# A change to a kernel

A Trainium2 kernel in Tile. Each change is traced through the code before it is run; then its result is given, and at the end why.

## The inputs

From the reference program:

~~~python
D_MODEL = 2048
BATCH = 1
SEQ = 512
DEPTH = 1
DEC_BATCH = 8
DEC_SEQ = 1
PAST_LEN = 256
PAGE_SIZE = 128
M_HEADS = 4
M_DK = 128
M_DV = 256
F_HEADS = 8
F_DH = 128
D_FF = 5632
CONV_W = 3
CHUNK = 128
Q_BLOCK = 128
NORM_EPS = 1e-6
M_QK = M_HEADS * M_DK
M_V = M_HEADS * M_DV
F_W = F_HEADS * F_DH
SPLIT_SIZES = (M_QK, M_QK, M_V, M_V, M_HEADS, M_HEADS, F_W, F_W, F_W, F_HEADS, D_MODEL, D_MODEL)
SPLIT_POINTS = tuple(sum(SPLIT_SIZES[:i + 1]) for i in range(len(SPLIT_SIZES) - 1))
P_IN = sum(SPLIT_SIZES)
IDX_M_FORGET = 5
IDX_F_FORGET = 9
kernel_name = 'hybrid_mlstm_fox_convffn_adaln_step'
~~~

The reference program's inputs, by name, type and shape:

~~~text
x_prompt: float32 [1, 512, 2048]
x_sample: float32 [8, 1, 2048]
c_prompt: float32 [1, 2048]
c_sample: float32 [8, 2048]
cache_k: float32 [1, 20, 128, 8, 128]
cache_v: float32 [1, 20, 128, 8, 128]
cache_logf: float32 [1, 20, 128, 8]
page_table: int32 [8, 2]
state_C: float32 [1, 8, 4, 256, 128]
state_n: float32 [1, 8, 4, 128]
state_m: float32 [1, 8, 4]
state_conv: float32 [1, 8, 2, 5632]
w_ada: float32 [1, 2048, 12288]
b_ada: float32 [1, 12288]
norm1_w: float32 [1, 2048]
w_in: float32 [1, 2048, 10256]
b_in: float32 [1, 10256]
m_hnorm_w: float32 [1, 1024]
f_qnorm_w: float32 [1, 128]
f_knorm_w: float32 [1, 128]
w_proj_a: float32 [1, 1024, 2048]
w_proj_b: float32 [1, 1024, 2048]
w_out: float32 [1, 2048, 2048]
norm2_w: float32 [1, 2048]
w_ffn_in: float32 [1, 2048, 11264]
conv_w: float32 [1, 3, 5632]
conv_b: float32 [1, 5632]
w_ffn_out: float32 [1, 5632, 2048]
~~~

## The kernel

This version passes the check below. Parts that the changes do not touch are left out, as marked.

~~~python
from contextlib import ExitStack
import numpy as np
import concourse.bass as bass
import concourse.tile as tile
from concourse import mybir
from concourse._compat import with_exitstack
from concourse.masks import make_identity
F32 = mybir.dt.float32
F32R = mybir.dt.float32r
BF16 = mybir.dt.bfloat16
I32 = mybir.dt.int32
AF = mybir.ActivationFunctionType
# ... lines 13 to 16 left out
KC = DM // P
# ... lines 18 to 23 left out
FH = 8
DK = 128
DFF = 5632
KF = DFF // P
# ... lines 28 to 51 left out
def tile_hybrid_step(ctx: ExitStack, tc: tile.TileContext, I, O):
# ... lines 53 to 95 left out
    xs = [st("x") for _ in range(KC)]
# ... lines 97 to 120 left out
    sel = mconst([P, FH], "sel", F32R)
    V.tensor_tensor(sel, ident[:, :FH], ident[:, 32:32 + FH], op=ALU.add)
# ... lines 123 to 137 left out
    def on(f, *a):
        return lambda: f(*a)
# ... lines 140 to 250 left out
    def run_pairs(units, late, start=-2):
        loads = {1: ((0, 0),), 2: ((1, 0), (1, 1)), 5: ((0, 1),)}
        for t in range(start, 7 * len(units) + 5):
            u, r = divmod(t, 7)
            now, nxt = (units[v] if 0 <= v < len(units) else None for v in (u, u + 1))
            for d in (2, 1):
                if 0 <= u - d < len(units):
                    units[u - d].after(r + 7 * d)
# ... lines 259 to 267 left out
            for d in (2, 1):
                if 0 <= u - d < len(units):
                    units[u - d].then(r + 7 * d)
# ... lines 271 to 299 left out
    def sums_r(parts):
        ps = [mm_ps("ms") for _ in range(2)]
# ... lines 302 to 335 left out
    class First:
# ... lines 337 to 386 left out
        def steps(self, c0, n):
            return [lambda s=s: self.part(c0, n, s) for s in range(KC // 2)] + [on(self.sums, n), on(self.finish, c0, n)]
    def ada_steps(which):
# ... lines 390 to 401 left out
        return [on(part, k) for k in range(0, KC, 2)] + [lambda: ada_store(which, box[1])]
# ... lines 403 to 421 left out
    groups = [(c0, j0, min(m, NPRE - j0)) for c0, _ in phases for j0 in range(0, NPRE, m)]
    raws = []
    def load_group(*js):
        if groups:
# ... lines 426 to 433 left out
            return on(rows, js[0], m) if js else None
# ... lines 435 to 576 left out
    for i, (c0, n) in enumerate(phases):
        todo = {j: [] for j in range(NPRE)}
        def put(j, f, *a):
            todo[j].append(on(f, *a))
# ... lines 581 to 641 left out
        for j in range(NPRE):
            for _ in range(visits.get(j, 0)):
                steps.pop(0)()
            for _ in range(PRE_STEPS):
# ... lines 646 to 711 left out
    lfg = mconst([P, NS * NPG, FH], "lfg")
# ... lines 713 to 715 left out
    acc, gt, _ = w_in("gates")
# ... lines 717 to 744 left out
    lfx = mconst([FH, NS], "lfx")
# ... lines 746 to 755 left out
    def g_cumsum():
# ... lines 757 to 777 left out
        nf = st("nf")[:FH, :SEQ]
        S.mul(nf, psf[32:40, :], -1.0)
        R["nF"] = rows_r(nf, FH)
# ... lines 781 to 798 left out
        for hh in range(MH):
# ... lines 800 to 818 left out
        hh = H.i
# ... lines 820 to 826 left out
        H.masks = nmb, dg
    def m_decay(H):
        hh = H.i
        nmb, dg = H.masks
        H.masks = None
        H.we = tiny("we")
        S.activation(H.we[:, :NB], aT[:, :, hh], AF.Exp, bias=nmb[:, SEQ - 1:SEQ])
        H.dts = []
# ... lines 835 to 862 left out
        H.pr = tiny("pr")
# ... lines 864 to 866 left out
        hh = H.i
# ... lines 868 to 870 left out
        H.ssc = ssc = tiny("ssc")
        H.sden = sden = tiny("sden")
# ... lines 873 to 899 left out
        hh = H.i
        Db, Ib = scb[:, hh, 0], scb[:, hh, 1]
        dv = tiny("dv")
        H.cq = cq = tiny("cq")
# ... lines 904 to 933 left out
        H.rd = rd = st("rd")
# ... lines 935 to 956 left out
        H.kt = st("kt")
# ... lines 958 to 966 left out
        H.kt = H.vt = None
    def m_tokens(H):
# ... lines 969 to 976 left out
        sq = [pt("sq") for _ in range(2)]
# ... lines 978 to 980 left out
        H.sq = parts_r(sq[0], V)
    def m_out(H, follows):
        between = [on(m_masks, follows), on(m_decay, follows)] if follows else ()
        r = rsqrt(sums_r(H.sq), 1.0 / 256, add=H.rd, between=between)
        H.rd = None
# ... lines 986 to 998 left out
    mheads = [Head() for _ in range(MH)]
    for hh, H in enumerate(mheads):
        H.i, H.vt, H.hm, H.v, H.o = hh, [], [], [], []
        H.q = m_proj("q")
        H.k = m_proj("k")
        if hh == 0:
            bg += [on(m_masks, H), on(m_decay, H)]
        else:
            bg += [None, None]
        bg += [on(m_rows, H), None, None, None]
        for j in range(NB):
            bg += [on(m_scores, H, j), None]
        bg += [on(m_dots, H)]
        H.v = [m_proj("v"), m_proj("v")]
        bg += [None, on(m_values, H, 0), on(m_values, H, 1), on(m_states, H), None, on(m_den, H), None, on(m_bound, H),
               on(m_keys, H), None, None, None, on(m_num, H, 0), None, on(m_num, H, 1), None, on(m_state, H)]
        H.o = [m_proj("o"), m_proj("o")]
        follows = mheads[hh + 1] if hh + 1 < MH else None
        bg += [None] * 9 + [on(m_tokens, H)] + [None] * 6 + [on(m_out, H, follows)]
    H = mheads = follows = None
# ... lines 1019 to 1032 left out
    hX = {n: [None] * 8 for n in range(1, 8)}
    for i in range(8):
        (ah, al), (bh, bl) = h[i], h[8 + i]
        hX[1][i], hX[2][i], hX[3][i] = (ah[:, :HN], al[:, :HN]), (bh[:, :HN], bl[:, :HN]), (bh[:, HN:N], bl[:, HN:N])
    dxf = dp.tile([16, P, 528], F32R, tag="dxf", name="dxf")
    def h_sums(i):
        u = [pt("hu") for _ in range(2)]
# ... lines 1040 to 1046 left out
        for n, f in ((5, b11), (6, b22), (7, b12), (4, b21)):
            t = st("hf", F32R) if n in (5, 6) else pt("hf", F32R)
            hX[n][i] = hi, lo = parts_of(t)
# ... lines 1050 to 1056 left out
    class GatePair(Pair):
        def __init__(self, gates):
            self.gates = gates
            super().__init__([I["w_in"][49 + g] for g in gates], hX, ORDER)
# ... lines 1061 to 1096 left out
    dv = dram([FH, P, N], "dv")
    class ValuePair(GatePair):
        def __init__(self, heads):
            self.heads = heads
            self.chunks = [25 + 3 * hh + 2 for hh in heads]
            Pair.__init__(self, [I["w_in"][i] for i in self.chunks], hX, ORDER)
        def out(self, e):
            hh = self.heads[e]
# ... lines 1105 to 1124 left out
    dqk = dram([2, FH, P, N], "dqk")
# ... lines 1126 to 1132 left out
    class QueryPair(GatePair):
        def __init__(self, hh):
            self.hh = hh
            self.chunks = [25 + 3 * hh, 25 + 3 * hh + 1]
            self.sq, self.parts = {}, {}
            Pair.__init__(self, [I["w_in"][i] for i in self.chunks], hX, ORDER)
        def after(self, r):
            b = [col(C_BIN + i - 1) for i in self.chunks]
            if r == 7:
                self.t = [pt("fq"), pt("fk")]
                S.activation(self.t[1][:, :HN], self.x, AF.Identity, bias=b[1], scale=-1.0)
            if r == 8:
                S.activation(self.t[1][:, HN:N], self.tt[:, HN:N], AF.Identity, bias=b[1], scale=-1.0)
                S.activation(self.t[0][:, :HN], self.tt[:, :HN], AF.Identity, bias=b[0])
                S.activation(self.t[0][:, HN:N], self.tg[:, :HN], AF.Identity, bias=b[0])
                self.tt = self.tg = None
        def then(self, r):
            for what, e in {8: ((self.square, 0),), 9: ((self.cast, 0), (self.square, 1)), 10: ((self.cast, 1),),
                            11: ((self.sums, 0),), 12: ((self.sums, 1),)}.get(r, ()):
                what(e)
        def square(self, e):
            self.sq[e] = pt("sq")
            S.activation(self.sq[e][:, :N], self.t[e][:, :N], AF.Square)
            G.dma_start(dqk[e, self.hh], self.t[e][:, :N])
            self.t[e] = None
        def cast(self, e):
            sq = self.sq.pop(e)
            self.parts[e] = hi, lo = pt("hi", F32R), pt("lo", F32R)
            S.copy(hi[:, :N], sq[:, :N])
            V.tensor_tensor(lo[:, :N], sq[:, :N], hi[:, :N].bitcast(F32), op=ALU.subtract)
        def sums(self, e):
            v = pt("rv")
            for p, a, b in sums_r(self.parts.pop(e)):
                S.copy(v[:1, a:b], p[:1])
            G.dma_start(dss[e, self.hh:self.hh + 1], v[:1, :N])
    def root_load():
        root["v"] = v = pt("rv")
        nc.sync.dma_start(v[:, :65], dss.rearrange("e h n -> (e h n)").rearrange("(p c) -> p c", p=P))
    def root_make():
        v, r, u = root.pop("v")[:, :65], pt("rr")[:, :65], pt("rt")[:, :65]
        V.tensor_scalar(v, v, 1.0 / DK, EPS, op0=ALU.mult, op1=ALU.add)
        log_exp()
        S.activation(r, v, AF.Ln)
        S.activation(r, r, AF.Exp, scale=-0.5)
        S.activation(u, r, AF.Square, scale=0.5 ** 0.5)
        V.tensor_tensor(u, u, v, op=ALU.mult)
        V.scalar_tensor_tensor(r, u, 1.5, r, op0=ALU.subtract, op1=ALU.mult)
        G.dma_start(drr.rearrange("e h n -> (e h n)").rearrange("(p c) -> p c", p=P), r)
    def rows_load():
        root["x"], root["r"] = pt("xr"), pt("rb")
        for e in range(2):
            o = slice(e * 64, e * 64 + 64)
            nc.sync.dma_start(root["x"][:, o].rearrange("p (h n) -> p h n", h=FH),
                              dqk[e, :, :, SEQ:N].rearrange("h p n -> p h n"))
            nc.sync.dma_start(root["r"][:, o].rearrange("p (h n) -> p h n", h=FH),
                              drr[e, :, SEQ:N].partition_broadcast(P))
    def rows_make():
        x, r = root.pop("x"), root.pop("r")
        V.tensor_tensor(x[:, :128], x[:, :128], r[:, :128], op=ALU.mult)
        for t, e, w in ((qS, 0, qwc), (kS, 1, nkw)):
            for g in range(2):
                o = e * 64 + g * 32
                V.tensor_scalar(t[:, g].rearrange("p b h -> p h b"),
                                x[:, o:o + 32].rearrange("p (h b) -> p h b", h=4), w, None, op0=ALU.mult)
    dqf = dram([2, NS, 4 * P], "dqf")
    def s_rows(e):
        ps = mm_ps("qSt")
        T.transpose(ps[:32, :P], qS[:, e].rearrange("p b h -> p (b h)"), ident)
        qrow = pt("qrow")
        V.tensor_copy(qrow[:32, :P], ps[:32, :P])
        nc.sync.dma_start(dqf[e].rearrange("b (h d) -> (b h) d", h=4), qrow[:32, :P])
    def s_load(i):
        e, b = divmod(i, NS)
        qb = pt("qb")
        nc.sync.dma_start(qb[:, :512], dqf[e, b].partition_broadcast(P))
        kps = [pt("kp") for _ in range(NPG)]
        W.k[i] = qb, kps
        for g, kp in enumerate(kps):
            gather(kp[:, :512], I["cache_k"], idx_h[e][:, b * NPG + g:b * NPG + g + 1])
    MV = Ordered(tc, nc.vector)
    class Pages:
        pass
    W = Pages()
    W.v, W.k = {}, {}
    root = {}
    dss, drr = dram([2, FH, N], "dss"), dram([2, FH, N], "drr")
    def f_load(H):
        H.q, H.k, H.rq, H.rk, H.v = (st("fi") for _ in range(5))
        for t, src in ((H.q, dqk[0, H.i]), (H.rq, drr[0, H.i].partition_broadcast(P)), (H.k, dqk[1, H.i]),
                       (H.rk, drr[1, H.i].partition_broadcast(P)), (H.v, dv[H.i])):
            nc.sync.dma_start(t[:, :N], src)
    def f_norm(H):
        for t, w, r in ((H.q, qwc, H.rq), (H.k, nkw, H.rk)):
            MV.scalar_tensor_tensor(t[:, :N], t[:, :N], w, r[:, :N], op0=ALU.mult, op1=ALU.mult)
        G.dma_start(O["kT"][:, H.i, :], H.k[:, :N])
        H.rq = H.rk = None
    heads = []
    for hh in range(FH):
        H = Head()
        H.i, H.p, H.pt, H.fs, H.sm, H.tp = hh, [], {}, {}, {}, {}
        heads.append(H)
    H = None
    gates = list(range(NG, KC + NB2))
    others = [GatePair(gates[2 * i:2 * i + 2]) for i in range(len(gates) // 2)]
# ... lines 1237 to 1243 stand in the diff
        late_ada[k] = [wraw(I["w_ada"][k * P:(k + 1) * P, SH2 * DM + e * 1024:SH2 * DM + (e + 1) * 1024])
                       for e in range(2)]
    def late_product(k):
        if k == 0:
            late_ada["ps"] = mm_ps("adp")
        raw = late_ada.pop(k)
        ada_mm(late_ada["ps"], [(k, raw[g // 2][:, g % 2 * 512:(g % 2 + 1) * 512], k == 0, k == KC - 1)
                                for g in range(4)], False)
        if k == KC - 1:
# ... lines 1253 to 1262 stand in the diff
    for j in range(KC):
        if j == KC - 3:
            early = {c: wraw(I["w_pa"][c]) for c in range(j, KC)}
        if j == KC - 2:
            units[0].load((1, 0), (1, 1))
        if j == KC - 1:
            units[0].load((0, 0), (0, 1))
        acc = dense(I["w_pa"][j], ya, "pa", raw=early.pop(j, None))
        if j == KC - 1:
            with tc.high_priority():
                units[0].ahead(-2)
                units[0].ahead(-1)
        if j < NG:
            t = sgs[j]
            V.tensor_tensor(z2(t), acc, z2(t), op=ALU.mult)
        else:
            t = pt("pao")
            S.copy(z2(t), acc)
        G.dma_start(dmg[j], t[:, :N])
        if j % 2 == 0 and j < KC - 2:
            h_sums(j // 2)
        if j == KC - 3:
            h_sums(KC // 2 - 1)
    assert not pending
    ya = sgs = t = None
    T, V, S = (Ordered(tc, e) for e in (T, V, S))
    for n in (7, 4):
        for i in range(8):
            t = st("hf", F32R)
            G.dma_start(t[:, :N], dxf[i + 8 * (n == 4)][:, :N])
            hX[n][i] = parts_of(t)
    run_pairs(units, late_steps, 0)
    hX = units = t = None
    T, V, S = nc.tensor, nc.vector, nc.scalar
    ups = st("ups")
    G.memset(ups[:, :P], 1.0)
    G.affine_select(ups[:, :P], ups[:, :P], pattern=[[-1, P]], compare_op=ALU.is_gt, fill=0.0,
                    base=0, channel_multiplier=1)
    lfd = mconst([FH, NS, FH], "lfd")
    V.tensor_tensor(lfd, lfx.unsqueeze(2).to_broadcast([FH, NS, FH]),
                    ident[:FH, :FH].unsqueeze(1).to_broadcast([FH, NS, FH]), op=ALU.mult)
    lg4 = lfg.rearrange("p (b g) h -> p g b h", g=NPG)
    psb = mm_ps("sbias")
    o0 = psb[:, 0:64].rearrange("p (b h) -> p b h", b=NS)
    o1 = psb[:, 64:128].rearrange("p (b h) -> p b h", b=NS)
    T.matmul(o0, ups[:, :P], lg4[:, 0], start=True, stop=False)
    T.matmul(o0, ones, lg4[:, 1], start=False, stop=False)
    T.matmul(o0, ones[:FH, :], lfd, start=False, stop=True)
    T.matmul(o1, ups[:, :P], lg4[:, 1], start=True, stop=False)
    T.matmul(o1, ones[:FH, :], lfd, start=False, stop=True)
    sbias = mconst([P, NPG, NS, FH], "sbias", tag="m0")
    V.tensor_copy(sbias, psb[:, :128].rearrange("p (g b h) -> p g b h", g=NPG, b=NS))
    vS = mconst([P, FH, NS], "vS")
    nc.sync.dma_start(vS, dv[:, :, SEQ:N].rearrange("h p n -> p h n"))
    yf = []
    log_exp()
    def highs(src, name, n):
        hi, lo = st(name + "h", F32R), st(name + "l", F32R)
        S.copy(hi[:, :n], src[:, :n])
        return hi, lo
    def lows(parts, src, n):
        hi, lo = parts
        MV.tensor_tensor(lo[:, :n], src[:, :n], hi[:, :n].bitcast(F32), op=ALU.subtract)
    def f_split(H):
        H.qr, H.kr = highs(H.q, "fq", SEQ), highs(H.k, "fk", SEQ)
    def f_split_low(H):
        lows(H.qr, H.q, SEQ)
        lows(H.kr, H.k, SEQ)
    def f_values(H):
        H.ps = ps = mm_ps("vtp")
        for j in range(NB):
            T.transpose(ps[:, j * P:(j + 1) * P], H.v[:, j * P:(j + 1) * P], ident)
        H.vt = highs(ps, "fv", 3 * P)
        H.last = st("last")
        S.copy(H.last[:, :P], ps[:, 3 * P:])
        H.v = None
    def f_values_low(H):
        lows(H.vt, H.ps, 3 * P)
        H.ps = None
    def f_forget(H):
        psb = spread(R["nF"], H.i, "nFb")
        H.nf = st("nfb")
# ... lines 1345 to 1353 left out
        H.fs[i] = ps
# ... lines 1355 to 1363 left out
        H.sm[i] = sm
# ... lines 1365 to 1377 left out
        H.pt[j] = highs(ps, "fp", w)
        H.tp[j] = ps
# ... lines 1380 to 1394 left out
        H.vt = H.last = H.y = None
    sc = mconst([P, NPG, NS, FH], "sc", tag="m1")
    pp = st("pp")
    yS = mconst([P, NS, FH], "yS")
    def s_scores(i):
        e, b = divmod(i, NS)
        qb, kps = W.k.pop(i)
        for g, kp in enumerate(kps):
            MV.tensor_tensor(kp[:, :512], kp[:, :512], qb[:, :512], op=ALU.mult)
            MV.tensor_reduce(sc[:, g, b, e * 4:e * 4 + 4], kp[:, :512].rearrange("p (h d) -> p h d", h=4),
                            axis=AX.X, op=ALU.add)
    def s_bias():
        MV.tensor_tensor(sc, sc, sbias, op=ALU.add)
    def s_turn():
        pqk = pt("pqk")[:, :64]
        MV.tensor_tensor(pqk.rearrange("p (b e h) -> p e b h", b=NS, e=2), qS, kS, op=ALU.mult)
        W.ps = ps = mm_ps("sS")
        for g in range(NPG):
            T.transpose(ps[:64, g * P:(g + 1) * P], sc[:, g].rearrange("p b h -> p (b h)"), ident)
        T.matmul(ps[:64, 256:257], pqk, ones[:, 0:1], start=True, stop=True)
    def s_max():
        ps = W.ps
        W.sm = sm = tiny("smx")
        MV.tensor_reduce(sm[:64, 0:1], ps[:64, :257], axis=AX.X, op=ALU.max)
        MV.tensor_scalar(sm[:64, 0:1], sm[:64, 0:1], -1.0, None, op0=ALU.mult)
        S.activation(pp[:64, :257], ps[:64, :257], AF.Exp, bias=sm[:64, 0:1], accum_out=sm[:64, 1:2])
        W.ps = None
    def s_scale():
        sm = W.sm
        MV.reciprocal(sm[:64, 1:2], sm[:64, 1:2])
        MV.tensor_scalar(pp[:64, :257], pp[:64, :257], sm[:64, 1:2], None, op0=ALU.mult)
        W.sm = None
    def s_weights():
        W.ps = ps = mm_ps("sPT")
        for g in range(NPG):
            T.transpose(ps[:, g * 64:(g + 1) * 64], pp[:64, g * P:(g + 1) * P], ident[:64, :64])
        T.matmul(ps[:, 128:192], pp[:64, 256:257].to_broadcast([64, P]), ident[:64, :64], start=True, stop=True)
        G.memset(pp[:, :512], 0.0)
    def s_places():
        ps = W.ps
        MV.tensor_tensor(yS, ps[:, 128:192].rearrange("p (b h) -> p b h", b=NS),
                         vS.rearrange("p h b -> p b h"), op=ALU.mult)
        pz = pp[:, :512].rearrange("p (g b i) -> p g b i", g=NPG, b=NS)
        MV.tensor_copy(pz[:, :, :, :FH], ps[:, :128].rearrange("p (g b h) -> p g b h", g=NPG, b=NS))
        W.pz = pz
        W.ps = None
    def s_gather(i):
        e, g, b = i // 8 % 2, i // 4 % 2, i // 16 * 4 + i % 4
        W.v[i] = (pt if i // 4 % 2 else st)("vp")
        gather(W.v[i][:, :512], I["cache_v"], idx_h[e][:, b * NPG + g:b * NPG + g + 1])
    def s_attend(n):
        g = n % 2
        if g == 0:
            W.o = mm_ps("sO")
        for b4 in range(4):
            T.matmul(W.o[32 * b4:32 * b4 + 32, :], W.pz[:, g, n // 4 * 4 + b4, :], W.v.pop(n * 4 + b4)[:, :512],
                     start=(g == 0), stop=(g == NPG - 1), tile_position=(0, 32 * b4))
        if g == 1:
            W.ob = pt("ob")
            S.copy(W.ob[:, :512], W.o)
    def s_heads(i):
        W.ps = ps = mm_ps("sOT")
        for h4 in range(4):
            T.transpose(ps[:, h4 * P:(h4 + 1) * P], W.ob[:, h4 * P:(h4 + 1) * P], ident)
    def s_add(i):
        bg4, e = divmod(i, 2)
        ps = W.ps
        W.ps = None
        for h4 in range(4):
            hh = e * 4 + h4
            MV.tensor_tensor(yS[:, bg4 * 4:bg4 * 4 + 4, hh], yS[:, bg4 * 4:bg4 * 4 + 4, hh],
                            ps[:, h4 * P:(h4 + 1) * P].rearrange("p (b i) -> p b i", b=4)[:, :, hh], op=ALU.add)
    plan = {}
    def put(s, f, *a):
        plan.setdefault(s, []).append(on(f, *a))
    def y_split(hh):
        yf[hh] = highs(yf[hh], "yf", SEQ), yf[hh]
    def y_low(hh):
        yf[hh], src = yf[hh]
        lows(yf[hh], src, SEQ)
    def y_sample(hh):
        hi, lo = yf[hh]
        S.copy(hi[:, SEQ:N], yS[:, :, hh])
        MV.tensor_tensor(lo[:, SEQ:N], yS[:, :, hh], hi[:, SEQ:N].bitcast(F32), op=ALU.subtract)
    HP = 22
# ... lines 1480 to 1486 stand in the diff
        put(b + 5, f_values_low, H)
        put(b + 1, f_forget, H)
        put(b + 3, f_values, H)
        for s, i in ((8, 0), (9, 1), (11, 2), (12, 3)):
            put(b + s, f_scores, H, i)
            put(b + s + 1, f_max, H, i)
            put(b + s + 3, f_scale, H, i)
        for j in range(3):
            put(b + 19 + j, f_turn, H, j)
            put(b + 21 + j, f_turn_low, H, j)
        for j in range(NB):
            put(b + 26 + j, f_attend, H, j)
        put(max(148 + 4 * hh, b + 31), y_split, hh)
        put(max(148 + 4 * hh, b + 31) + 1, y_low, hh)
    for i in range(16):
        if i > 1:
            put(6 + 7 * i, s_load, i)
        put(18 + 7 * i, s_scores, i)
    put(126, s_bias)
    put(127, s_turn)
    put(129, s_max)
    put(131, s_scale)
    put(132, s_weights)
    put(134, s_places)
    for i in range(8):
        put(126 + i, s_gather, i)
    for n in range(8):
        t = 137 + 5 * n
        put(t, s_attend, n)
        for i in range(n * 4 + 8, min(n * 4 + 12, 32)):
            put(t + 1 + i % 4, s_gather, i)
        if n % 2:
            put(t + 7, s_heads, n // 2)
            put(t + 8, s_add, n // 2)
    for hh in range(FH):
        put(183 if hh < FH - 1 else 188, y_sample, hh)
    def run(fs):
        for f in fs:
            f()
    assert not bg
    bg += [on(run, plan[i]) if i in plan else None for i in range(max(plan) + 1)]
    H = None
    mg = [None] * KC
    def fetch_gate(j):
        mg[j] = st("sgm")
        nc.sync.dma_start(mg[j][:, :N], dsg[j])
    for j in range(NB2, KC):
        i = 1 + 24 + 24 + KC + j
        acc = dense(I["w_in"][i], h, "gate")
        t = st("sgm")
        S.activation(z2(t), acc, AF.Identity, bias=col(C_BIN + i - 1))
        G.dma_start(dsg[j], t[:, :N])
    t = None
    flush()
    order = [j for i in range(8) for j in (i, 8 + i)]
    for j in order[:4]:
        fetch_gate(j)
    h = None
    mX = {n: [None] * 8 for n in range(1, 8)}
    def hl_parts(pool, tag, src, n=N):
        hi, lo = (pool.tile([P, 528], F32R, tag=tag, name=nm("mf")) for _ in range(2))
        S.copy(hi[:, :n], src[:, :n])
        V.tensor_tensor(lo[:, :n], src[:, :n], hi[:, :n].bitcast(F32), op=ALU.subtract)
        return [(hi[:, o:o + HN], lo[:, o:o + HN]) for o in (0, HN)]
    def m_first(i):
        a = mg[i]
        hi, lo = mX[1][i] = parts_of(st("mf", F32R))
        S.copy(hi, a[:, :HN])
        V.tensor_tensor(lo, a[:, :HN], hi.bitcast(F32), op=ALU.subtract)
    def m_second(i):
        mX[2][i], mX[3][i] = hl_parts(hp, "hl", mg[8 + i])
    def quarters(i):
        return [t[:, o:o + HN] for t in (mg[i], mg[8 + i]) for o in (0, HN)]
    def m_sums(i, part):
        b11, b12, b21, b22 = quarters(i)
        if part == 0:
            V.tensor_tensor(b11, b11, b12, op=ALU.subtract)
            V.tensor_tensor(b12, b22, b12, op=ALU.subtract)
        if part == 1:
            V.scalar_tensor_tensor(b22, b22, -1.0, b11, op0=ALU.mult, op1=ALU.subtract)
# ... lines 1567 to 1675 left out
    units = [WoPair(c) for c in range(0, KC, 2)]
    early = {}
    for n, j in enumerate(order):
        if n == KC - 3:
            early = {c: wraw(I["w_pb"][c]) for c in order[n:]}
        if n == KC - 2:
# ... lines 1682 to 1691 left out
            units[0].load((0, 0), (0, 1))
        if n == KC - 1:
            units[0].load((1, 0), (1, 1))
# ... lines 1695 to 1701 left out
        if n == KC - 1:
            with tc.high_priority():
                units[0].split(1)
                units[0].total(1)
                units[0].total(2)
                units[0].total(4)
                units[0].split(3)
# ... lines 1709 to 1744 left out
    W2 = units[-1]
# ... lines 1746 to 1754 left out
    def half_squares(z):
        a, b = z * HN, (z + 1) * HN
        if z:
            W2.sq = [pt("sq") for _ in range(2)]
# ... lines 1759 to 1772 left out
    run_pairs(units, {
# ... lines 1774 to 1776 left out
    mX = units = None
# ... lines 1778 to 1972 left out
    class Whole:
# ... lines 1974 to 1979 left out
        def split_features(self, i):
            t = self.raw.pop(("f", i))
            hi, lo = (hp.tile([P, 528], F32R, tag="hl", name=nm("fe")) if i < 2 else st("fe", F32R) for _ in range(2))
# ... lines 1983 to 1991 left out
        def products(self, c):
            out = self.acc[c] = [mm_ps("fo")[:, :HN] for _ in range(2)]
# ... lines 1994 to 2003 left out
        def turn(self, c):
# ... lines 2005 to 2008 left out
            for _ in range(2 if c % 3 == 1 else 1):
# ... lines 2010 to 2012 left out
        def begin(self, t):
# ... lines 2014 to 2030 left out
            return {t - 5: a, t - 3: b(0), t - 2: b(2), t - 1: b(4), **{t + c: on(self.turn, c) for c in range(5)}}
    def forms_of(f0):
        fX = {n: [None] * 8 for n in range(1, 8)}
        raw, b4 = {}, []
        def load(i):
            if i < 8:
                raw[i] = [pt("fr") for _ in range(2)]
# ... lines 2038 to 2082 left out
        steps = [on(load, 0)]
        for i in range(8):
            steps += [on(one, i), on(two, i)]
        return fX, steps + [on(one, 8)], [on(last, j) for j in range(4)]
# ... lines 2087 to 2111 left out
    def rest_of(whole, units, last):
        for c in range(5, KC - 2):
            whole.turn(c)
            if c == KC - 4:
                units[0].load((0, 0), (1, 0), (1, 1))
        units[0].load((0, 1))
        late = {-2: on(whole.turn, KC - 2), -1: on(whole.turn, KC - 1)}
        late.update({r: on(lambda r: (r == 0 and whole.out(KC - 1), last[r]()), r) for r in range(4)})
        return late
    box = {}
    def g2_load(k):
        ts = box[k] = [(pt if k % 2 else st)("ar") for _ in range(4)]
# ... lines 2124 to 2142 left out
    for k in range(0, KC, 2):
        t = 7 * (4 + 2 * k)
        g2.update({t + 1: on(g2_load, k), t + 2: on(g2_load, k + 1), t + 5: on(g2_product, k)})
    g2.update({7 * 36: g2_out, 7 * 36 + 2: g2_turn})
    units = [FfnPair(f) for f in range(3, KF)]
    units[0].load((0, 0), (1, 0), (1, 1), (0, 1))
    whole = [Whole(0), Whole(KF // 2)]
    pairs1, pairs2 = units_of(whole[0], NR), units_of(whole[1], KF // 2 + NR)
    run_pairs(units, {-2: lambda: eight(2, 1, 1, (0, 1), w), -1: lambda: (whole_copy(2), sum_parts(7)),
                         1: lambda: sum_parts(4), 2: lambda: whole_conv(2), 3: lambda: whole_gate(2),
                         **g2, **whole[0].begin(7 * len(units))})
    G.dma_start(O["cvp"], cvp)
    G.dma_start(O["cvs"], stc)
    X = xa = hb = acc = units = w = None
    units, last = pairs1
    run_pairs(units, {**rest_of(whole[0], units, last), **whole[1].begin(7 * len(units))})
    units, last = pairs2
    run_pairs(units, rest_of(whole[1], units, last))
    cf.release()
_OUTS = {
    "yT": [P, KC, N], "kT": [P, FH, N], "vT": [P, FH, N], "lf": [FH, N],
# ... lines 2164 to 2166 left out
def _pack(inp):
# ... lines 2168 to 2188 left out
    for h in range(FH):
# ... lines 2190 to 2206 left out
    d["cache_logf"] = a["cache_logf"].reshape(-1, FH)
# ... lines 2208 to 2243 left out
~~~

## The check

Each version is built for the chip and then run in the instruction-level simulator with its race detector on. The run must end, and the outputs must be finite and agree with the reference within bounds. A version can fail by a data race, a semaphore race, a deadlock, NaN or inf, wrong values, a read of memory that it has not written, or a refusal by the build. The simulator fills memory that was never written with NaN and refuses most reads of bytes that still belong to an earlier tile. Tile gives a tile its slot at its first write; tiles of one tag take their slots in the order in which the code first writes them, while other ready work may be reordered; a deadlock over slots is found when the kernel is built.

## Change 1, to the kernel above

~~~diff
--- before.py
+++ after.py
@@ -1237,7 +1237,7 @@
     others[1:1] = [ValuePair((2 * i, 2 * i + 1)) for i in range(FH // 2)]
     units = []
     for hh in range(FH):
-        units += [QueryPair(hh)] + [others.pop(0) for _ in range(1 + hh % 2)]
+        units += [QueryPair(hh), others.pop(0)]
     units += others
     late_ada = {}
     def late_load(k):
@@ -1253,10 +1253,10 @@
             late_ada["sb"] = ada_out(late_ada.pop("ps"), 4)
     def late_turn():
         ada_store(SH2, late_ada.pop("sb"))
-    t0 = 7 * (len(units) - 2)
-    late_steps = {7 * (KC + 2): late_turn, t0 + 1: root_load, t0 + 3: root_make, t0 + 6: rows_load, t0 + 8: rows_make,
-                  t0 + 9: lambda: (hX.pop(5), f_load(heads[0])), t0 + 10: lambda: (s_rows(0), s_rows(1)),
-                  t0 + 12: lambda: (s_load(0), s_load(1)), t0 + 13: on(f_norm, heads[0])}
+    t0, tq = 7 * (len(units) - 2), 7 * (2 * FH)
+    late_steps = {7 * (KC + 2): late_turn, tq + 2: root_load, tq + 5: root_make, tq + 8: rows_load, tq + 11: rows_make,
+                  tq + 15: lambda: (s_rows(0), s_rows(1)), t0 + 9: lambda: (hX.pop(5), f_load(heads[0])),
+                  t0 + 11: lambda: (s_load(0), s_load(1)), t0 + 13: on(f_norm, heads[0])}
     for k in range(KC):
         late_steps.update({7 * (1 + k) + 3: on(late_load, k), 7 * (1 + k) + 6: on(late_product, k)})
     early = {}
@@ -1480,7 +1480,7 @@
     for hh, H in enumerate(heads):
         b = 1 + hh * HP
         if hh:
-            put(b - 18, f_load, H)
+            put(b - 20, f_load, H)
             put(b, f_norm, H)
         put(b + 2, f_split, H)
         put(b + 4, f_split_low, H)
~~~

### Trace

1. The hunks in order.
 - Units list: one `others` unit follows each `QueryPair`, where it was one or two. This alters the use order of `w_in` chunks, `pt` tiles, and DRAM `dqk`, `dss`, `dv`.
 - `late_steps`: `root_load`, `root_make`, `rows_load`, `rows_make` and `s_rows` move to `tq`+2, +5, +8, +11, +15, with `tq = 112`. `s_load(0)` and `s_load(1)` move from t0+12 to t0+11. These touch `pt`, one `mm_ps` bank per `s_rows`, and `drr`, `dqf`.
 - `f_load` moves from b-18 to b-20, so five `st` tiles of "fi" are taken two steps earlier.

2. Does the list still hold every unit? The old loop popped 12 from `others`; the new one pops 8 and `units += others` adds the rest. Each unit appears once. `QueryPair(hh)` sits at index 2*hh, so hh=7 is at 14. The value pairs sit at 3, 5, 7 and 9.

3. How long is the list? In the old order head 7 was at 17, and its last `sums` ran at 119+12 = 131. The old `root_load` was at t0+1 and had to follow it, so t0 is at least 133 and there are at least 21 units. Hence t0+9 is at least 142.

4. Is `dss` full before `root_load`? Head 7 starts at 98. Its `square` steps run at 106 and 107, `cast` at 107 and 108, and `sums` at 109 and 110. `root_load` is at 114. The first head's sums are at 11 and 12, a middle head's (hh=4, base 56) at 67 and 68. All `dss` and `dqk` writes are traced first, so Tile records the read after them.

5. Do dictionary keys collide? `late_load` holds 10, 17, ..., 115 and `late_product` 13, 20, ..., 118; `late_turn` holds 126. The new keys are 114, 117, 120, 123 and 127. None coincide. t0+9, t0+11 and t0+13 lie above all of them, and the last trip is t0+18, so each one runs.

6. Names: `root["v"]` is written at 114 and popped at 117; "x" and "r" are written at 120 and popped at 123. `drr` is written at 117 and read at 120. `qS` and `kS` are written at 123, and `qS` is transposed at 127. `dqf` is written at 127 and read from t0+11. `f_load(heads[0])` at t0+9 follows `drr`, `dqk` and `dv` (last value pair near 63+20).

7. PSUM: `adp` lives from 13 to 118. `s_rows` at 127 comes after that bank is given up, and each "qSt" is copied out directly by `V.tensor_copy`. The bank count is left out, but the bank `adp` held during earlier units is back by then.

8. `pt` pressure: does alternating queries hold more? Old order already had Q2 V2 Q3 and Q0 G0 Q1. A unit is called through r=20, but a `QueryPair` acts only through r=12, so neighbours overlap. Q V Q is a shape found in both. The root tiles start after the last query's `sums`, with only gate pairs around them. At t0+11 the six tiles of `s_load` come one step sooner, and `qrow` is long gone.

9. `st` pressure from `f_load`: for a head with base b, the next head's five tiles now come at b+2, behind `f_split` in the same step. Old step b+4 held: q, k, four split parts, `nfb`, `fvh`, `fvl`, `last`, and five new, 15. New step b+2 holds q, k, v, four parts, `nfb`, five new: 13. At b+3 `f_values` adds three while v ends, giving 15. So this count reaches 15 in both, one step earlier in the new version.

10. The worst place is hh=7: `f_load` at 135, with head 5's turned parts, `vt` and `last` held to 140, finished `yf` tiles, and four `vp` tiles from 126 to 129. That totals in the mid thirties. The slot count of `st` is left out. One bound is visible: `hX` 4 to 7 takes 32 `st` tiles at once, so at least 32 exist. If short, the loads would wait on `f_attend` at 137 to 140 while `fvh` queues behind them, a possible cycle. The printed lines neither confirm nor exclude it.

11. `f_load` at b-20 for hh=1 is key 3, nonnegative, and `f_norm` at b still follows. Its DRAM sources are complete. No new operand kind appears: the transposes, copies and DMAs are the same instructions.

12. Weighing: ordering, keys and data all close. The riskiest new access is the `root_load` read of `dss` at 114, closed by `12: ((self.sums, 1),)` giving 110. The remaining risk is a slot deadlock in `st`, which rests on unseen counts. The forecast is a pass.

Verdict before the run: it passes the check (chance of passing: 70 in 100).

### Result

The version passed the check. It also gave the right result on a Trainium2 chip.

## Why change 1 passed

A near version read memory that it had not written, or went out of bounds:

~~~text
RuntimeError: Attempt to read data for sbuf tensor ada_135 (id: 35) accessed memory that's uninitialized
~~~

From that version to this one:

~~~diff
--- before.py
+++ after.py
@@ -1256,5 +1256,5 @@
     t0, tq = 7 * (len(units) - 2), 7 * (2 * FH)
     late_steps = {7 * (KC + 2): late_turn, tq + 2: root_load, tq + 5: root_make, tq + 8: rows_load, tq + 11: rows_make,
-                  tq + 14: lambda: (s_rows(0), s_rows(1)), t0 + 9: lambda: (hX.pop(5), f_load(heads[0])),
+                  tq + 15: lambda: (s_rows(0), s_rows(1)), t0 + 9: lambda: (hX.pop(5), f_load(heads[0])),
                   t0 + 11: lambda: (s_load(0), s_load(1)), t0 + 13: on(f_norm, heads[0])}
     for k in range(KC):
~~~

The schedule is a Python dict keyed by step, so two equal keys leave one entry. `7 * (KC + 2): late_turn` is key 7 * 18 = 126, and `tq` is 7 * 16 = 112. In this version `tq + 15: lambda: (s_rows(0), s_rows(1))` is key 127, so `late_turn` survives and runs `ada_store(SH2, late_ada.pop("sb"))`.

The near version wrote `tq + 14`, which is also 126. It stands later in the same literal, so it silently replaced `late_turn`. The SH2 part of the adaLN result was then not stored by `late_turn`, and no other printed call of `ada_store` names SH2. The message, an uninitialized read of `ada_135`, fits that missing store; that this tile holds SH2 is likely, since the line that creates it is left out.

The other `tq` keys, 114, 117, 120 and 123, miss the `late_load` keys 10 to 115 and the `late_product` keys 13 to 118, both in steps of 7. The update loop therefore overwrites nothing. The data order holds too: the last `sums` of head 7 comes at 98 + 12 = 110, before `root_load` at 114. The rule comes from the code and Python's dict; the message confirms its effect.

The trace in hindsight. Step 5 decided it: it listed `late_turn` at 126 and the moved keys up to 127, and found none equal. That is the exact collision the near version has. Step 12 nevertheless named the `dss` read as the riskiest access, though the margin of one step between 126 and 127 was the thinner one.

Step 3's lower bound on the list length was inferred from the old schedule, and steps 7, 8, 9 and 10 rest on pool sizes or lines left out; "mid thirties" in step 10 is an estimate. The pass settles the open doubt of step 10: taking the "fi" tiles at b-20 causes no slot deadlock.

To carry over. When steps are moved in a schedule held as a dict, compute every key, including those added later by `update`. Where a key holds one step, as in `late_steps`, two equal keys drop one step without an error, and it shows only when its output is read.
